# A change to a kernel

A Trainium2 kernel in Tile for eight cores. Each change is traced through the code before it is run; then its result is given, and at the end why.

## The inputs

From the reference program:

~~~python
D_MODEL = 1024
BATCH = 1
SEQ = 1024
DEPTH = 2
N_MIXERS = 2
GRID_W = 64
Q_BLOCK = 128
EPS = 1e-6
A_HEAD_DIM = 64
A_N_HEADS = D_MODEL // (2 * A_HEAD_DIM)
A_ROT = A_HEAD_DIM // 4
ROPE_THETA_1D = 500000.0
B_HEAD_DIM = 128
B_N_HEADS = D_MODEL // B_HEAD_DIM
B_N_KV = max(1, B_N_HEADS // 4)
B_GROUP = B_N_HEADS // B_N_KV
ROPE_THETA_AXIAL = 10000.0
D_FF = -(-8 * D_MODEL // (3 * 256)) * 256
N_A_LAYERS = (DEPTH + 1) // 2
N_B_LAYERS = DEPTH // 2
kernel_name = "hybrid_diffattn_axialgqa_adaln_encoder"
_drawn_inputs = setup_float32
def setup_float32(seed: int = 0) -> dict:
    key = jax.random.key(0)
    ks = jax.random.split(key, 24)
    f32 = jnp.float32
    D = D_MODEL
    nrm = lambda k, shape, s: jax.random.normal(k, shape, f32) * s
    b_qkv_out = B_N_HEADS * B_HEAD_DIM + 2 * B_N_KV * B_HEAD_DIM
    return {
        "x": nrm(ks[0], (BATCH, SEQ, D), 1.0),
        "c": nrm(ks[1], (BATCH, D), 1.0),
        "ada_w": nrm(ks[2], (DEPTH, D, 6 * D), 0.5 * D ** -0.5),
        "ada_b": nrm(ks[3], (DEPTH, 6 * D), 0.01),
        "norm1_g": 1.0 + nrm(ks[4], (DEPTH, D), 0.02),
        "norm2_g": 1.0 + nrm(ks[5], (DEPTH, D), 0.02),
        "a_w_qkv": nrm(ks[6], (N_A_LAYERS, D, 3 * D), D ** -0.5),
        "a_w_o": nrm(ks[7], (N_A_LAYERS, D, D), D ** -0.5),
        "a_lam_q1": nrm(ks[8], (N_A_LAYERS, A_HEAD_DIM), 0.1),
        "a_lam_k1": nrm(ks[9], (N_A_LAYERS, A_HEAD_DIM), 0.1),
        "a_lam_q2": nrm(ks[10], (N_A_LAYERS, A_HEAD_DIM), 0.1),
        "a_lam_k2": nrm(ks[11], (N_A_LAYERS, A_HEAD_DIM), 0.1),
        "a_subln_g": 1.0 + nrm(ks[12], (N_A_LAYERS, 2 * A_HEAD_DIM), 0.02),
        "b_w_qkv": nrm(ks[13], (N_B_LAYERS, D, b_qkv_out), D ** -0.5),
        "b_w_o": nrm(ks[14], (N_B_LAYERS, B_N_HEADS * B_HEAD_DIM, D), (B_N_HEADS * B_HEAD_DIM) ** -0.5),
        "b_qnorm_g": 1.0 + nrm(ks[15], (N_B_LAYERS, B_HEAD_DIM), 0.02),
        "b_knorm_g": 1.0 + nrm(ks[16], (N_B_LAYERS, B_HEAD_DIM), 0.02),
        "f_w_in": nrm(ks[17], (DEPTH, D, 2 * D_FF), D ** -0.5),
        "f_w_out": nrm(ks[18], (DEPTH, D_FF, D), D_FF ** -0.5),
        "final_g": 1.0 + nrm(ks[19], (D,), 0.02),
    }
def setup_float32(seed=0):
    import zlib
    import numpy as np
    out = dict(_drawn_inputs(seed))
    spreads = {}
    factors = {'ada_b': 3.309,
     'norm1_g': 8.0,
     'norm2_g': 6.912,
     'a_lam_q1': 6.535,
     'a_lam_k1': 8.0,
     'a_lam_q2': 64.0,
     'a_subln_g': 8.0,
     'b_qnorm_g': 8.0,
     'b_knorm_g': 8.0,
     'final_g': 8.307,
     'a_lam_k2': 8.0}
    for name, (base, spread) in spreads.items():
        noise = np.random.default_rng([zlib.crc32(name.encode()), seed]).standard_normal(out[name].shape)
        drawn = base * np.exp(spread * noise) if base else spread * noise
        out[name] = __import__('jax').numpy.asarray(drawn.astype(out[name].dtype))
    for name, factor in factors.items():
        out[name] = (out[name] * factor).astype(out[name].dtype)
    return out
def setup_inputs():
    return {k: jnp.asarray(v).astype(jnp.bfloat16) for k, v in setup_float32(0).items()}
~~~

## The kernel

This version passes the check below.

~~~python
import math
import ml_dtypes
import numpy as np
from concourse import bass, mybir
from concourse.kernels.custom_comms.mesh import (
    tile_mesh_allgather_device,
    tile_mesh_alltoall_device,
)
GROUPS = [list(range(8))]
S = 1024
D = 1024
P = 128
NT = 8
FF = 2816
EPS = 1e-6
LAM_INIT = [0.8 - 0.6 * math.exp(-0.3 * i) for i in range(2)]
F32 = mybir.dt.float32
F16 = mybir.dt.float16
BF16 = mybir.dt.bfloat16
F32R = mybir.dt.float32r
ENG = mybir.EngineType
ALU = mybir.AluOpType
ACTF = mybir.ActivationFunctionType
AX = mybir.AxisListType
RING = 11
def input_shard_spec():
    return {}
def _tables():
    t = np.arange(S)
    half = 8
    fr = 500000.0 ** (-np.arange(half, dtype=np.float32) / half)
    ang = t[:, None].astype(np.float32) * fr[None].astype(np.float32)
    c, s = np.cos(ang), np.sin(ang)
    ra = np.stack([np.concatenate([c, c], 1), np.concatenate([-s, s], 1)], 1)
    ra = ra.reshape(NT, P, 2, 16).transpose(1, 2, 0, 3).reshape(P, 2 * NT * 16)
    half = 32
    fr = 10000.0 ** (-np.arange(half, dtype=np.float32) / half)
    ar = (t // 64)[:, None].astype(np.float32) * fr[None].astype(np.float32)
    ac = (t % 64)[:, None].astype(np.float32) * fr[None].astype(np.float32)
    cb = np.concatenate([np.cos(ar), np.cos(ar), np.cos(ac), np.cos(ac)], 1)
    sb = np.concatenate([-np.sin(ar), np.sin(ar), -np.sin(ac), np.sin(ac)], 1)
    rb = np.concatenate([cb, sb], 1)
    return ra.astype(np.float32), rb.astype(np.float32)
def kernel(tc, ins, outs):
    nc = tc.nc
    out = outs[0]
    ra_np, rb_np = _tables()
    ra_d = nc.inline_tensor(ra_np, name="rope_a")
    rb_d = nc.inline_tensor(rb_np, name="rope_b")
    idh_d = nc.inline_tensor(np.eye(P, dtype=np.float16), name="ident_h")
    idb_d = nc.inline_tensor(np.eye(P).astype(ml_dtypes.bfloat16), name="ident_b")
    pid_s = nc.sync.partition_id()
    pid_a = nc.scalar.partition_id()
    V, A, G, T = nc.vector, nc.scalar, nc.gpsimd, nc.tensor
    import contextlib
    es = contextlib.ExitStack()
    with es:
        cst = es.enter_context(tc.sbuf_pool(name="cst", bufs=1))
        wring = es.enter_context(tc.sbuf_pool(name="wring", bufs=RING))
        psum = es.enter_context(tc.psum_pool(name="psum", bufs=1))
        def psA(name):
            return psum.tile([P, 1024], F32, name=name, tag="A", bufs=3)
        def psB(name, dt=F32, n=None):
            n = n or (512 if dt == F32 else 1024)
            return psum.tile([P, n], dt, name=name, tag="B", bufs=2)
        def after(a, b):
            tc.add_manual_dep(a.ins, b.ins.name, mybir.DependencyInfo(mybir.DependencyClass.Sync, mybir.DependencyReason.DATA), reason="order")
        def ordered():
            return tc.manual_schedule(engines={ENG.PE, ENG.DVE, ENG.Activation})
        gate_ins = [None]
        items = []
        def add_item(name, parts):
            items.append((name, parts))
        def wo_items(nm, w):
            for h in range(2):
                add_item(
                    f"{nm}{h}",
                    [
                        (
                            2 * q * 1024,
                            2 * 1024,
                            w[0][(h * 4 + 2 * q) * P : (h * 4 + 2 * q + 2) * P, :].rearrange("(k p) n -> p k n", p=P),
                        )
                        for q in range(2)
                    ],
                )
        def ffn_items(l):
            wi, w2 = ins["f_w_in"][l], ins["f_w_out"][l]
            def o_item(j):
                add_item(
                    f"f{l}_o{j}",
                    [
                        (2 * q * 1024, 2048, w2[j * 512 + q * 256 : j * 512 + (q + 1) * 256, :].rearrange("(k p) n -> p k n", p=P))
                        for q in range(2 if j < 5 else 1)
                    ],
                )
            for j in range(6):
                if j < 5:
                    for gu in range(2):
                        c0 = gu * FF + j * 512
                        add_item(
                            f"f{l}_{'gu'[gu]}{j}",
                            [
                                (4 * q * 512, 4 * 512, wi[q * 512 : (q + 1) * 512, c0 : c0 + 512].rearrange("(k p) n -> p k n", p=P))
                                for q in range(2)
                            ],
                        )
                else:
                    add_item(
                        f"f{l}_gu{j}",
                        [
                            (gu * 2048, 2048, wi[:, gu * FF + j * 512 : gu * FF + j * 512 + 256].rearrange("(k p) n -> p k n", p=P))
                            for gu in range(2)
                        ],
                    )
                if j:
                    o_item(j - 1)
            o_item(5)
        adw = ins["ada_w"]
        add_item("adar", [(0, 4096, adw[0][:, bass.ds(pid_s * 512 + 2048, 512)].rearrange("(k p) n -> p k n", p=P))])
        for h in range(2):
            add_item(f"ada1{h}", [(0, 3072, adw[1][:, bass.ds(pid_s * 768 + h * 384, 384)].rearrange("(k p) n -> p k n", p=P))])
        wo_items("woA", ins["a_w_o"])
        ffn_items(0)
        for c in (0, 1, 2):
            add_item(
                f"wb{c}",
                [
                    (4 * q * 512, 2048, ins["b_w_qkv"][0][q * 512 : (q + 1) * 512, c * 512 : (c + 1) * 512].rearrange("(k p) n -> p k n", p=P))
                    for q in range(2)
                ],
            )
        wo_items("woB", ins["b_w_o"])
        ffn_items(1)
        ring = {}
        nxt = [0]
        def prefetch(upto):
            while nxt[0] < min(upto, len(items)):
                name, parts = items[nxt[0]]
                t = wring.tile([P, 4096], BF16, name=name, tag="w")
                for off, ln, src in parts:
                    n = src.shape[2]
                    dma = nc.sync.dma_start(out=t[:, off : off + ln].rearrange("p (k n) -> p k n", n=n), in_=src)
                    if gate_ins[0] is not None:
                        after(dma, gate_ins[0])
                ring[name] = t
                nxt[0] += 1
        used = [0]
        def take(name):
            assert items[used[0]][0] == name, (items[used[0]][0], name)
            prefetch(used[0] + 1)
            used[0] += 1
            return ring[name]
        def ahead():
            prefetch(used[0] + RING)
        idh = cst.tile([P, P], F16, name="idh")
        idb = cst.tile([P, P], BF16, name="idb")
        idr = cst.tile([P, P], F32R, name="idr")
        vec = cst.tile([P, P], BF16, name="vec")
        cvec = cst.tile([16, P], BF16, name="cvec")
        wsrc = cst.tile([P, 512], F16, name="wsrc")
        V.memset(wsrc[:], 1.0)
        ones_h = cst.tile([P, P], F16, name="ones_h")
        rope_a = cst.tile([P, 2, NT, 16], F32, name="rope_a_s")
        rope_b = cst.tile([P, 2, P], F32, name="rope_b_s")
        lamv = cst.tile([P, 4, 64], BF16, name="lamv")
        gqk = cst.tile([P, 2, P], BF16, name="gqk")
        fin_g = cst.tile([P, D], BF16, name="fin_g")
        x_own = cst.tile([P, D], BF16, name="x_own")
        xres = cst.tile([P, D], F32, name="xres")
        mod0 = cst.tile([P, 48], F32, name="mod0")
        mod1 = cst.tile([P, 48], F32, name="mod1")
        vT = cst.tile([P, P], F32, name="vT")
        nhalf = cst.tile([P, 16], F32, name="nhalf")
        warm = cst.tile([P, 2], F32, name="warm")
        V.memset(ones_h[:], 1.0)
        V.memset(nhalf[:], -0.5)
        V.memset(warm[:], 0.0)
        A.dma_start(out=cvec[0:8, :], in_=ins["c"][0].rearrange("(k n) -> k n", n=P))
        A.dma_start(out=cvec[8:9, :], in_=ins["a_subln_g"][:, :])
        A.dma_start(out=idb[:], in_=idb_d[:, :])
        A.dma_start(out=vec[0:96, :], in_=ins["ada_b"][:, :].rearrange("l (b n) -> (l b) n", n=P))
        A.dma_start(out=vec[96:112, :], in_=ins["norm1_g"][:, :].rearrange("l (b n) -> (l b) n", n=P))
        A.dma_start(out=vec[112:128, :], in_=ins["norm2_g"][:, :].rearrange("l (b n) -> (l b) n", n=P))
        att = es.enter_context(contextlib.ExitStack())
        apool = att.enter_context(tc.sbuf_pool(name="apool", bufs=1))
        qk = apool.tile([P, NT, 256], F32R, name="qk")
        vv = apool.tile([P, NT, P], F16, name="vv")
        qT = apool.tile([P, S], F32R, name="qT")
        kT = apool.tile([P, S], F32R, name="kT")
        p1 = contextlib.ExitStack()
        xp = p1.enter_context(tc.sbuf_pool(name="xp", bufs=1))
        ada_u = xp.tile([P, 8, 256], BF16, name="ada_u")
        nc.sync.dma_start(out=ada_u[:], in_=adw[0][:, bass.ds(pid_s * 256, 256)].rearrange("(k p) n -> p k n", p=P))
        nc.sync.dma_start(out=x_own[:], in_=ins["x"][0][bass.ds(pid_s * P, P), :])
        wa = xp.tile([P, 8, 384], BF16, name="wa")
        for j in range(3):
            nc.sync.dma_start(
                out=wa[:, :, j * P : (j + 1) * P],
                in_=ins["a_w_qkv"][0][:, bass.ds(pid_s * P + j * D, P)].rearrange("(k p) n -> p k n", p=P),
            )
        xn = []
        def load_x(t):
            xt = xp.tile([P, D], BF16, name=f"xn{t}", tag="xn", bufs=5)
            d = nc.sync.dma_start(out=xt[:], in_=ins["x"][0, t * P : (t + 1) * P, :])
            if gate_ins[0] is not None:
                after(d, gate_ins[0])
            xn.append(xt)
        load_x(0)
        cps = psB("cps", BF16)
        T.transpose(cps[:, 0:9], cvec[0:9, :], idb[0:9, 0:9])
        cc = cst.tile([P, 9], F32, name="cc")
        V.tensor_copy(cc[:], cps[:, 0:9])
        th = cst.tile([P, 8], F32, name="th")
        V.tensor_scalar(out=th[:], in0=cc[:, 0:8], scalar1=-1.0, scalar2=87.0, op0=ALU.mult, op1=ALU.min)
        A.activation(th[:], th[:], ACTF.Exp)
        V.tensor_scalar(out=th[:], in0=th[:], scalar1=1.0, scalar2=None, op0=ALU.add)
        V.reciprocal(th[:], th[:])
        cond = cst.tile([P, 8], F16, name="cond")
        V.tensor_tensor(out=cond[:], in0=th[:], in1=cc[:, 0:8], op=ALU.mult)
        sub_g = cst.tile([P, 1], F32, name="sub_g")
        V.tensor_scalar(out=sub_g[:], in0=cc[:, 8:9], scalar1=1.0 - LAM_INIT[0], scalar2=None, op0=ALU.mult)
        vps = psB("vps", BF16)
        T.transpose(vps[:, 0:P], vec[:], idb[:])
        V.tensor_copy(vT[:], vps[:, 0:P])
        def matvec(ps, col, w, b):
            for k in range(8):
                T.matmul(ps[:, col : col + 1], lhsT=w[:, k, b * P : (b + 1) * P], rhs=cond[:, k : k + 1], start=(k == 0), stop=(k == 7))
        m1s = cst.tile([P, 3], F32, name="m1s")
        m1r = cst.tile([P, 8, 3], F32, name="m1r")
        junk = xp.tile([P, D], BF16, name="junk")
        A.activation(junk[:], x_own[:], ACTF.Square, accum_out=m1s[:, 2:3])
        mps = psB("mps")
        for b in range(2):
            matvec(mps, b, ada_u, b)
        V.tensor_copy(m1s[:, 0:2], mps[:, 0:2])
        with nc.named_scope("x_mod1"):
            tile_mesh_allgather_device(tc, m1r[:], m1s[:], "R p f -> S p R f", replica_groups=GROUPS)
        got1 = V.tensor_tensor(out=mod0[:, 0:16].rearrange("p (r f) -> p r f", f=2), in0=m1r[:, :, 0:2], in1=vT[:, 0:16].rearrange("p (r f) -> p r f", f=2), op=ALU.add)
        gate_ins[0] = got1
        rstd = cst.tile([P, 8], F32, name="rstd")
        ssq = cst.tile([P, 8], F32, name="ssq")
        V.tensor_scalar(out=ssq[:], in0=m1r[:, :, 2], scalar1=1.0 / D, scalar2=EPS, op0=ALU.mult, op1=ALU.add)
        G.tensor_tensor(out=rstd[:], in0=ssq[:], in1=nhalf[:, 0:8], op=ALU.pow)
        gs = cst.tile([P, 4, 8], F32, name="gs")
        def make_gs(i, mod, sc, gcol):
            V.scalar_tensor_tensor(out=gs[:, i, :], in0=mod[:, sc * 8 : sc * 8 + 8], scalar=1.0, in1=vT[:, gcol : gcol + 8], op0=ALU.add, op1=ALU.mult)
        make_gs(0, mod0, 1, 96)
        load_x(1)
        nc.sync.dma_start(out=idh[:], in_=idh_d[:, :])
        nc.sync.dma_start(out=rope_a[:], in_=ra_d[:, :].rearrange("p (a t f) -> p a t f", a=2, t=NT))
        load_x(2)
        for i, nm in enumerate(("a_lam_q1", "a_lam_k1", "a_lam_q2", "a_lam_k2")):
            nc.sync.dma_start(out=lamv[:, i, :], in_=ins[nm][0].partition_broadcast(P))
        for t in range(3, NT):
            load_x(t)
        xTs = [wring.tile([P, 2, S], F32R, name=f"xT{k}", tag="w") for k in range(4)]
        prefetch(RING - 4)
        gate_ins[0] = None
        nc.sync.dma_start(out=rope_b[:], in_=rb_d[bass.ds(pid_s * P, P), :].rearrange("p (a f) -> p a f", a=2))
        for i, nm in enumerate(("b_qnorm_g", "b_knorm_g")):
            nc.sync.dma_start(out=gqk[:, i, :], in_=ins[nm][0].partition_broadcast(P))
        nc.sync.dma_start(out=fin_g[:], in_=ins["final_g"][:].partition_broadcast(P))
        wah = xp.tile([P, 8, 384], F32R, name="wah")
        shb = xp.tile([P, 8, P], F16, name="shb")
        bias = xp.tile([P, 384], F32, name="bias")
        def x_tile(t):
            tp = psum.tile([P, 8, P], BF16, name="xtp", tag="A", bufs=3)
            for k in range(8):
                T.transpose(tp[:, k, :], xn[t][:, k * P : (k + 1) * P], idb[:])
            sl = slice(t * P, (t + 1) * P)
            for h in range(2):
                A.copy(xTs[2 + h][:, :, sl], tp[:, 4 + 2 * h : 6 + 2 * h, :])
                V.tensor_copy(xTs[h][:, :, sl], tp[:, 2 * h : 2 * h + 2, :])
        def qkv_tile(t):
            qp = qps[t]
            V.scalar_tensor_tensor(out=qk[:, t, :], in0=qp[:, 0:256], scalar=rstd[:, t : t + 1], in1=bias[:, 0:256], op0=ALU.mult, op1=ALU.add)
            V.scalar_tensor_tensor(out=vv[:, t, :], in0=qp[:, 256:384], scalar=rstd[:, t : t + 1], in1=bias[:, 256:384], op0=ALU.mult, op1=ALU.add)
            v4 = qk[:, t, :].rearrange("p (g f) -> p g f", f=64)
            r1 = xp.tile([P, 4, 16], F32, name="r1", bufs=2)
            r2 = xp.tile([P, 4, 16], F32, name="r2", bufs=2)
            cb = rope_a[:, 0, t : t + 1, :].to_broadcast([P, 4, 16])
            sb0 = rope_a[:, 1, t : t + 1, 0:8].to_broadcast([P, 4, 8])
            sb1 = rope_a[:, 1, t : t + 1, 8:16].to_broadcast([P, 4, 8])
            G.tensor_tensor(out=r1[:], in0=v4[:, :, 0:16], in1=cb, op=ALU.mult)
            G.tensor_tensor(out=r2[:, :, 0:8], in0=v4[:, :, 8:16], in1=sb0, op=ALU.mult)
            G.tensor_tensor(out=r2[:, :, 8:16], in0=v4[:, :, 0:8], in1=sb1, op=ALU.mult)
            G.tensor_tensor(out=v4[:, :, 0:16], in0=r1[:], in1=r2[:], op=ALU.add)
        def qk_T(t):
            qkp = psB("qkp")
            T.matmul(qkp[:, 0:P], lhsT=qk[:, t, 0:P], rhs=idr[:], start=True, stop=True)
            T.matmul(qkp[:, P : 2 * P], lhsT=qk[:, t, P:256], rhs=idr[:], start=True, stop=True)
            sl = slice(t * P, (t + 1) * P)
            A.activation(qT[:, sl], qkp[:, 0:P], ACTF.Copy, scale=0.125)
            A.copy(kT[:, sl], qkp[:, P : 2 * P])
        with ordered():
            x_tile(0)
            for k in range(8):
                if k % 3 == 2:
                    A.activation(wah[:, k, :], wa[:, k, :], ACTF.Copy, scale=gs[:, 0, k : k + 1])
                else:
                    V.tensor_scalar(out=wah[:, k, :], in0=wa[:, k, :], scalar1=gs[:, 0, k : k + 1], scalar2=None, op0=ALU.mult)
            A.copy(shb[:], mod0[:, 0:8].unsqueeze(2).to_broadcast([P, 8, P]))
            qps = {}
            def qkv_mm(t):
                qps[t] = psA("qp")
                for k in range(8):
                    T.matmul(qps[t][:, 0:384], lhsT=xTs[k // 2][:, k % 2, t * P : (t + 1) * P], rhs=wah[:, k, :], start=(k == 0), stop=(k == 7))
            qkv_mm(0)
            bps = psB("bps")
            for k in range(8):
                T.matmul(bps[:, 0:384], lhsT=shb[:, k, :], rhs=wa[:, k, :], start=(k == 0), stop=(k == 7))
            V.tensor_copy(bias[:], bps[:, 0:384])
            x_tile(1)
            for t in range(NT + 2):
                if t < NT:
                    qkv_tile(t)
                if t + 1 < NT:
                    qkv_mm(t + 1)
                if t + 2 < NT:
                    x_tile(t + 2)
                if t == 0:
                    V.tensor_copy(idr[:], idh[:])
                if t >= 2:
                    qk_T(t - 2)
        ldot = cst.tile([P, 2], F32, name="ldot")
        ljunk = cst.tile([P, 64], F32, name="ljunk")
        for i in range(2):
            V.tensor_tensor_reduce(out=ljunk[:], in0=lamv[:, 2 * i, :], in1=lamv[:, 2 * i + 1, :], scale=1.0, scalar=0.0, op0=ALU.mult, op1=ALU.add, accum_out=ldot[:, i : i + 1])
        lex = cst.tile([P, 2], F32, name="lex")
        A.activation(lex[:], ldot[:], ACTF.Exp)
        lam = cst.tile([P, 4], F32, name="lam")
        V.tensor_tensor(out=lam[:, 0:1], in0=lex[:, 0:1], in1=lex[:, 1:2], op=ALU.subtract)
        V.tensor_scalar(out=lam[:, 0:1], in0=lam[:, 0:1], scalar1=LAM_INIT[0], scalar2=None, op0=ALU.add)
        V.tensor_scalar(out=lam[:, 1:2], in0=lam[:, 0:1], scalar1=-1.0, scalar2=None, op0=ALU.mult)
        V.tensor_tensor(out=lam[:, 2:3], in0=lam[:, 0:1], in1=lam[:, 1:2], op=ALU.max)
        V.tensor_scalar(out=lam[:, 2:3], in0=lam[:, 2:3], scalar1=1.0, scalar2=None, op0=ALU.max)
        coef = cst.tile([P, 2], F32, name="coef")
        V.reciprocal(coef[:, 0:1], lam[:, 2:3])
        V.tensor_tensor(out=coef[:, 1:2], in0=lam[:, 1:2], in1=coef[:, 0:1], op=ALU.mult)
        idc = cst.tile([P, 2, P], F32, name="idc")
        for c in range(2):
            V.tensor_scalar(out=idc[:, c, :], in0=idh[:], scalar1=coef[:, c : c + 1], scalar2=None, op0=ALU.mult)
        lsq = cst.tile([P, 3], F32, name="lsq")
        V.tensor_tensor(out=lsq[:, 0:1], in0=coef[:, 0:1], in1=coef[:, 0:1], op=ALU.mult)
        V.tensor_scalar(out=lsq[:, 0:1], in0=lsq[:, 0:1], scalar1=EPS, scalar2=1e-30, op0=ALU.mult, op1=ALU.add)
        V.tensor_scalar(out=lsq[:, 1:2], in0=coef[:, 0:1], scalar1=1.8446742e19, scalar2=None, op0=ALU.mult)
        V.tensor_tensor(out=lsq[:, 1:2], in0=lsq[:, 1:2], in1=lsq[:, 1:2], op=ALU.mult)
        m2s = cst.tile([P, 10], F32, name="m2s")
        m2r = cst.tile([P, 8, 10], F32, name="m2r")
        tabC = cst.tile([P, 2, P], F32, name="tabC")
        tabS = cst.tile([P, 2, P], F32, name="tabS")
        p1.close()
        send = apool.tile([P, 8, P], F16, name="sendA")
        recv = cst.tile([P, 8, P], F16, name="recvA")
        apool = att.enter_context(tc.sbuf_pool(name="apool2", bufs=1, reuse_waits="tile"))
        shifts = [None, (mod0, 3), (mod1, 0), (mod1, 3)]
        def make_gate(pool, l, k):
            mod = (mod0, mod1)[l]
            base = (2, 5)[k] * 8
            gate = cst.tile([P, D], F32, name=f"gate{l}{k}", tag=f"gate{k}")
            dg = pool.tile([P, 8, P], F16, name="dg")
            for b in range(8):
                V.tensor_scalar(out=dg[:, b, :], in0=idh[:], scalar1=mod[:, base + b : base + b + 1], scalar2=None, op0=ALU.mult)
            for h in range(2):
                gp = psB("gp")
                T.matmul(gp[:], lhsT=ones_h[:], rhs=dg[:, 4 * h : 4 * h + 4, :].rearrange("p a b -> p (a b)"), start=True, stop=True)
                A.copy(gate[:, h * 512 : (h + 1) * 512], gp[:])
            return gate
        class Softmax:
            def __init__(self, pool, ncomp, q_of, k_of, idc):
                self.pool, self.ncomp, self.q_of, self.k_of, self.idc = pool, ncomp, q_of, k_of, idc
                self.sp, self.nm, self.Pc, self.dg, self.w, self.L = {}, {}, {}, {}, {}, {}
            def scores(self, i, c):
                if i >= NT:
                    return
                sp = psA("sp")
                for h in range(2):
                    T.matmul(sp[:, h * 512 : (h + 1) * 512], lhsT=self.q_of(c, i), rhs=self.k_of(c, h), start=True, stop=True)
                nm = self.pool.tile([P, 1], F32, name="nm", bufs=4)
                V.tensor_reduce(out=nm[:], in_=sp[:], axis=AX.X, op=ALU.max, negate=True)
                self.sp[i, c], self.nm[i, c] = sp, nm
            def exp(self, i, c):
                if i >= NT:
                    return
                pt = self.pool.tile([P, S], F16, name="pt", bufs=2 * self.ncomp + 2)
                L = self.pool.tile([P, 1], F32, name="L", bufs=4)
                A.activation(pt[:], self.sp[i, c][:], ACTF.Exp, bias=self.nm[i, c][:], scale=1.0, accum_out=L[:])
                self.Pc[i, c], self.L[i, c] = pt, L
            def diag(self, i, c):
                if i >= NT:
                    return
                rl = self.pool.tile([P, 1], F32, name="rl", bufs=4)
                V.reciprocal(rl[:], self.L[i, c][:])
                d = self.pool.tile([P, P], F16, name="dgc", bufs=4)
                G.tensor_scalar(out=d[:], in0=self.idc[c], scalar1=rl[:], scalar2=None, op0=ALU.mult)
                self.dg[i, c] = d
            def transposed(self, i, hh, eng):
                if hh == 0:
                    self.w[i] = self.pool.tile([P, 8, P], F16, name="wT", bufs=2)
                tp = psB("tp")
                for kk in range(4):
                    k = hh * 4 + kk
                    for c in range(self.ncomp):
                        T.matmul(tp[:, kk * P : (kk + 1) * P], lhsT=self.Pc[i, c][:, k * P : (k + 1) * P], rhs=self.dg[i, c][:], start=(c == 0), stop=(c == self.ncomp - 1))
                dst = self.w[i][:, hh * 4 : hh * 4 + 4, :].rearrange("p a b -> p (a b)")
                if eng == "A":
                    A.copy(dst, tp[:])
                else:
                    V.tensor_copy(dst, tp[:])
        smA = Softmax(
            apool, 2,
            lambda c, i: qT[c * 64 : (c + 1) * 64, i * P : (i + 1) * P],
            lambda c, h: kT[c * 64 : (c + 1) * 64, h * 512 : (h + 1) * 512],
            [idc[:, c, :] for c in range(2)],
        )
        ohs = {}
        def pv_A(i):
            op = psB("op")
            for k in range(8):
                T.matmul(op[:, 0:P], lhsT=smA.w[i][:, k, :], rhs=vv[:, k, :], start=(k == 0), stop=(k == 7))
            oc = apool.tile([P, P], F32, name="oc", bufs=3)
            V.tensor_copy(oc[:], op[:, 0:P])
            ohs[i] = [None, oc, None]
        def subln(i):
            oc = ohs[i][1]
            os_ = apool.tile([P, 4], F32, name="os", bufs=3)
            oj = apool.tile([P, P], F32, name="oj", bufs=2)
            A.activation(oj[:], oc[:], ACTF.Square, accum_out=os_[:, 0:1])
            G.tensor_scalar(out=os_[:, 1:2], in0=os_[:, 0:1], scalar1=1.0 / P, scalar2=lsq[:, 0:1], op0=ALU.mult, op1=ALU.add)
            G.tensor_tensor(out=os_[:, 2:3], in0=os_[:, 1:2], in1=nhalf[:, 0:1], op=ALU.pow)
            (V if i == NT - 1 else G).tensor_scalar(out=os_[:, 3:4], in0=os_[:, 0:1], scalar1=lsq[:, 1:2], scalar2=None, op0=ALU.is_le)
            ohs[i][0] = os_
        def out_A(i):
            os_, oc, _ = ohs[i]
            oh = ohs[i][2] = apool.tile([P, P], F16, name="oh", bufs=2)
            V.tensor_scalar(out=oh[:], in0=oc[:], scalar1=os_[:, 2:3], scalar2=os_[:, 3:4], op0=ALU.mult, op1=ALU.mult)
        def tr_A(i):
            otp = psB("otp", F16)
            T.transpose(otp[:, 0:P], ohs[i][2][:], idh[:])
            ohs[i][1] = otp
        def send_A(i):
            otp = ohs[i][1]
            A.activation(send[:, i, :], otp[:, 0:P], ACTF.Copy, scale=sub_g[:, 0:1])
        def mods(i):
            mp = psB("mps2")
            if i < 2:
                w = ring["adar"] if i else take("adar")
                for b in range(2):
                    matvec(mp, b, w[:].rearrange("p (k n) -> p k n", n=512), 2 * i + b)
                V.tensor_copy(m2s[:, 2 * i : 2 * i + 2], mp[:, 0:2])
            else:
                w = take(f"ada1{i - 2}")
                for b in range(3):
                    matvec(mp, b, w[:, 0:3072].rearrange("p (k n) -> p k n", n=384), b)
                V.tensor_copy(m2s[:, 4 + 3 * (i - 2) : 7 + 3 * (i - 2)], mp[:, 0:3])
            ahead()
        with ordered():
            smA.scores(0, 0)
            smA.scores(0, 1)
            smA.exp(0, 0)
            smA.scores(1, 0)
            mods(0)
            mods(1)
            smA.diag(0, 0)
            smA.exp(0, 1)
            smA.diag(0, 1)
            for i in range(NT + 2):
                smA.exp(i + 1, 0)
                smA.scores(i + 1, 1)
                smA.diag(i + 1, 0)
                if 1 <= i <= NT:
                    subln(i - 1)
                if i < NT:
                    smA.transposed(i, 0, "A")
                smA.exp(i + 1, 1)
                if i < NT:
                    smA.transposed(i, 1, "V")
                smA.scores(i + 2, 0)
                if i >= 2:
                    tr_A(i - 2)
                    send_A(i - 2)
                smA.diag(i + 1, 1)
                if i < NT:
                    pv_A(i)
                if 1 <= i <= NT:
                    out_A(i - 1)
                if i < 2:
                    mods(i + 2)
                if i == 2:
                    with nc.named_scope("x_mod2"):
                        tile_mesh_allgather_device(tc, m2r[:], m2s[:], "R p f -> S p R f", replica_groups=GROUPS)
        V.tensor_tensor(out=mod0[:, 16:48].rearrange("p (r f) -> p r f", f=4), in0=m2r[:, :, 0:4], in1=vT[:, 16:48].rearrange("p (r f) -> p r f", f=4), op=ALU.add)
        V.tensor_tensor(out=mod1[:].rearrange("p (r f) -> p r f", f=6), in0=m2r[:, :, 4:10], in1=vT[:, 48:96].rearrange("p (r f) -> p r f", f=6), op=ALU.add)
        make_gs(1, mod0, 4, 112)
        make_gs(2, mod1, 1, 104)
        make_gs(3, mod1, 4, 120)
        V.tensor_copy(xres[:], x_own[:])
        with nc.named_scope("x_oA"):
            tile_mesh_alltoall_device(tc, recv[:], send[:], replica_groups=GROUPS)
        g00 = make_gate(apool, 0, 0)
        A.activation(warm[:, 0:1], recv[:, 0, 0:1], ACTF.Silu)
        att.close()
        rows = es.enter_context(tc.sbuf_pool(name="rows", bufs=1))
        CH = [(0, 512), (512, 256), (768, 256)]
        KORD = (0, 4, 1, 5, 2, 6, 3, 7)
        def keep_warm(n):
            wp = psB("wp")
            for _ in range(n):
                T.matmul(wp[:], lhsT=ones_h[:], rhs=wsrc[:], start=True, stop=True)
        class Row:
            def __init__(self, last=False):
                self.tmps = []
                self.st = rows.tile([P, 6], F32, name="st", bufs=2)
                self.xr = xres if last else rows.tile([P, D], F32R, name="xr", bufs=2)
            def chunk(self, j, ps, gate):
                c0, n = CH[j]
                sl = slice(c0, c0 + n)
                tmp = rows.tile([P, 512], F32, name="tmp", bufs=3)
                V.tensor_tensor(out=tmp[:, 0:n], in0=ps[:, sl], in1=gate[:, sl], op=ALU.mult)
                V.tensor_tensor(out=self.xr[:, sl], in0=xres[:, sl], in1=tmp[:, 0:n], op=ALU.add)
                jk = rows.tile([P, 512], F16, name="jk", bufs=2)
                A.activation(jk[:, 0:n], self.xr[:, sl], ACTF.Square, accum_out=self.st[:, j : j + 1])
                self.tmps.append((sl, tmp[:, 0:n]))
            def commit(self):
                for sl, tmp in self.tmps:
                    G.tensor_tensor(out=xres[:, sl], in0=xres[:, sl], in1=tmp, op=ALU.add)
            def rstd32(self):
                st = self.st
                V.tensor_scalar(out=st[:, 3:4], in0=st[:, 0:1], scalar1=st[:, 1:2], scalar2=D * EPS, op0=ALU.add, op1=ALU.add)
                V.tensor_tensor(out=st[:, 4:5], in0=st[:, 3:4], in1=st[:, 2:3], op=ALU.add)
                G.tensor_tensor(out=st[:, 5:6], in0=st[:, 4:5], in1=nhalf[:, 0:1], op=ALU.pow)
                return st[:, 5:6]
            def norm_T(self, gi):
                r = self.rstd32()
                mod, m = shifts[gi]
                self.commit()
                dr = rows.tile([P, P], F32R, name="dr", bufs=2)
                V.tensor_scalar(out=dr[:], in0=idr[:], scalar1=r, scalar2=32.0, op0=ALU.mult, op1=ALU.mult)
                tps = [psB("ntp") for _ in range(2)]
                ht = rows.tile([P, 8, P], F16, name="ht", bufs=2)
                for kk in range(4):
                    for hh in range(2):
                        k = hh * 4 + kk
                        T.matmul(tps[hh][:, kk * P : (kk + 1) * P], lhsT=self.xr[:, k * P : (k + 1) * P], rhs=dr[:], start=True, stop=True)
                for kk in range(4):
                    for hh in range(2):
                        k = hh * 4 + kk
                        g_, s_ = gs[:, gi, k : k + 1], mod[:, m * 8 + k : m * 8 + k + 1]
                        src = tps[hh][:, kk * P : (kk + 1) * P]
                        if hh == 0:
                            V.tensor_scalar(out=ht[:, k, :], in0=src, scalar1=g_, scalar2=s_, op0=ALU.mult, op1=ALU.add)
                        else:
                            A.activation(ht[:, k, :], src, ACTF.Identity, scale=g_, bias=s_)
                return ht
        def out_proj(nm, rc, gate):
            row = Row()
            yp = psA("yp")
            ws = [take(f"{nm}{hh}") for hh in range(2)]
            for j, (c0, n) in enumerate(CH):
                for k in range(8):
                    T.matmul(yp[:, c0 : c0 + n], lhsT=rc[:, k, :], rhs=ws[k // 4][:, (k % 4) * 1024 + c0 : (k % 4) * 1024 + c0 + n], start=(k == 0), stop=(k == 7))
                row.chunk(j, yp, gate)
            ahead()
            return row
        def ffn(l, row, gate, mid=None):
            ht = row.norm_T(1 + 2 * l)
            yp = psA("fy")
            row2 = Row(last=(l == 1))
            def first(j):
                gp = psA("gu")
                n = 512 if j < 5 else 256
                if j < 5:
                    for gu in range(2):
                        w = take(f"f{l}_{'gu'[gu]}{j}")
                        for k in KORD:
                            T.matmul(gp[:, gu * 512 : gu * 512 + 512], lhsT=ht[:, k, :], rhs=w[:, k * 512 : (k + 1) * 512], start=(k == 0), stop=(k == 7))
                        ahead()
                else:
                    w = take(f"f{l}_gu{j}")
                    for gu in range(2):
                        for k in range(8):
                            T.matmul(gp[:, gu * 512 : gu * 512 + 256], lhsT=ht[:, k, :], rhs=w[:, gu * 2048 + k * 256 : gu * 2048 + (k + 1) * 256], start=(k == 0), stop=(k == 7))
                    ahead()
                sg = rows.tile([P, 512], F32, name="sg", bufs=2)
                A.activation(sg[:, 0:n], gp[:, 0:n], ACTF.Silu)
                ah = rows.tile([P, 512], F16, name="ah", bufs=2)
                V.tensor_tensor(out=ah[:, 0:n], in0=gp[:, 512 : 512 + n], in1=sg[:, 0:n], op=ALU.mult)
                return ah
            def transposed(j, ah):
                nk = 4 if j < 5 else 2
                tp = psB("ftp", F16)
                for k in range(nk):
                    T.transpose(tp[:, k * P : (k + 1) * P], ah[:, k * P : (k + 1) * P], idh[:])
                at = rows.tile([P, 512], F16, name="at", bufs=2)
                V.tensor_copy(at[:, 0 : nk * P], tp[:, 0 : nk * P])
                return at
            def second(j, at, w, h):
                nk = 4 if j < 5 else 2
                for k in range(nk):
                    T.matmul(yp[:, h * 512 : (h + 1) * 512], lhsT=at[:, k * P : (k + 1) * P], rhs=w[:, k * 1024 + h * 512 : k * 1024 + (h + 1) * 512], start=(j == 0 and k == 0), stop=(j == 5 and k == nk - 1))
            prev = None
            for j in range(6):
                ah = first(j)
                if j == 1 and mid is not None:
                    mid()
                if prev is not None:
                    at = transposed(j - 1, prev)
                    w = take(f"f{l}_o{j - 1}")
                    second(j - 1, at, w, 0)
                    if j < 5:
                        second(j - 1, at, w, 1)
                        ahead()
                prev = ah
            at5 = transposed(5, prev)
            w5 = take(f"f{l}_o5")
            second(5, at5, w5, 0)
            row2.chunk(0, yp, gate)
            second(4, at, w, 1)
            second(5, at5, w5, 1)
            ahead()
            row2.chunk(1, yp, gate)
            row2.chunk(2, yp, gate)
            return row2
        rowA = out_proj("woA", recv, g00)
        def tables():
            for i, sc in enumerate((P ** -0.5, 1.0)):
                V.scalar_tensor_tensor(out=tabC[:, i, :], in0=rope_b[:, 0, :], scalar=sc, in1=gqk[:, i, :], op0=ALU.mult, op1=ALU.mult)
                gv = gqk[:, i, :].rearrange("p (r h f) -> p r h f", r=2, h=2)
                sv = rope_b[:, 1, :].rearrange("p (r h f) -> p r h f", r=2, h=2)
                ov = tabS[:, i, :].rearrange("p (r h f) -> p r h f", r=2, h=2)
                for h in range(2):
                    V.scalar_tensor_tensor(out=ov[:, :, h, :], in0=sv[:, :, h, :], scalar=sc, in1=gv[:, :, 1 - h, :], op0=ALU.mult, op1=ALU.mult)
        with contextlib.ExitStack() as gpx:
            gpl = gpx.enter_context(tc.sbuf_pool(name="gpl", bufs=1))
            g01 = make_gate(gpl, 0, 1)
            rowA2 = ffn(0, rowA, g01, mid=tables)
        bp = contextlib.ExitStack()
        bpool = bp.enter_context(tc.sbuf_pool(name="bpool", bufs=1))
        PAY = 384
        sendB = bpool.tile([P, 8, PAY], F16, name="sendB")
        recvB = bpool.tile([P, 8, PAY], F16, name="recvB")
        ht = rowA2.norm_T(2)
        held = []
        for c in (0, 1, 2):
            w = take(f"wb{c}")
            qp = psA("bq")
            for k in KORD:
                T.matmul(qp[:, 0:512], lhsT=ht[:, k, :], rhs=w[:, k * 512 : (k + 1) * 512], start=(k == 0), stop=(k == 7))
            nh = 2 if c == 2 else 4
            ti = 1 if c == 2 else 0
            if c == 2:
                for g in range(2):
                    src = qp[:, 256 + g * P : 256 + (g + 1) * P]
                    A.copy(sendB[:, 4 * g : 4 * g + 4, 256:384], src.unsqueeze(1).to_broadcast([P, 4, P]))
            ms = bpool.tile([P, 12], F32, name="ms", bufs=2)
            sq = bpool.tile([P, P], F32, name="sq", bufs=2)
            for a in range(nh):
                A.activation(sq[:], qp[:, a * P : (a + 1) * P], ACTF.Square, accum_out=ms[:, a : a + 1])
            V.tensor_scalar(out=ms[:, 4 : 4 + nh], in0=ms[:, 0:nh], scalar1=1.0 / P, scalar2=EPS, op0=ALU.mult, op1=ALU.add)
            G.tensor_tensor(out=ms[:, 8 : 8 + nh], in0=ms[:, 4 : 4 + nh], in1=nhalf[:, 0:nh], op=ALU.pow)
            t1 = bpool.tile([P, 4, P], F32, name="t1", bufs=2)
            t2 = bpool.tile([P, 4, P], F32, name="t2", bufs=2)
            qv = qp[:, 0 : nh * P].rearrange("p (a b) -> p a b", b=P)
            V.tensor_tensor(out=t1[:, 0:nh, :], in0=qv, in1=tabC[:, ti : ti + 1, :].to_broadcast([P, nh, P]), op=ALU.mult)
            qs = qv.rearrange("p a (r h f) -> p a r h f", r=2, h=2)
            to = t2[:, 0:nh, :].rearrange("p a (r h f) -> p a r h f", r=2, h=2)
            for h in range(2):
                tb = tabS[:, ti, :].rearrange("p (r h f) -> p r h f", r=2, h=2)[:, :, h, :]
                V.tensor_tensor(out=to[:, :, :, h, :], in0=qs[:, :, :, 1 - h, :], in1=tb.unsqueeze(1).to_broadcast([P, nh, 2, 32]), op=ALU.mult)
            qh = bpool.tile([P, 4, P], F32R, name="qh", bufs=2)
            V.tensor_tensor(out=qh[:, 0:nh, :], in0=t1[:, 0:nh, :], in1=t2[:, 0:nh, :], op=ALU.add)
            tp = psB("btp")
            for a in range(nh):
                dq = bpool.tile([P, P], F32R, name="dq", bufs=4)
                V.tensor_scalar(out=dq[:], in0=idr[:], scalar1=ms[:, 8 + a : 9 + a], scalar2=None, op0=ALU.mult)
                T.matmul(tp[:, a * P : (a + 1) * P], lhsT=qh[:, a, :], rhs=dq[:], start=True, stop=True)
            if c == 2:
                for g in range(2):
                    A.copy(sendB[:, 4 * g : 4 * g + 4, 128:256], tp[:, g * P : (g + 1) * P].unsqueeze(1).to_broadcast([P, 4, P]))
            else:
                A.copy(sendB[:, 4 * c : 4 * c + 4, 0:P], tp[:, 0:512].rearrange("p (a b) -> p a b", b=P))
        A.activation(warm[:, 0:1], sendB[:, 0, 128:129], ACTF.Exp, scale=0.0)
        with nc.named_scope("x_qkvB"):
            tile_mesh_alltoall_device(tc, recvB[:], sendB[:], replica_groups=GROUPS)
        send2 = bpool.tile([P, 8, P], F16, name="send2")
        recv2 = bpool.tile([P, 8, P], F16, name="recv2")
        smB = Softmax(
            bpool, 1,
            lambda c, i: recvB[:, i, 0:P],
            lambda c, h: recvB[:, 4 * h : 4 * h + 4, P : 2 * P],
            [idr[:].bitcast(F32)],
        )
        def pv_B(i):
            op = psB("opb")
            for k in range(8):
                T.matmul(op[:, 0:P], lhsT=recvB[:, k, 256:384], rhs=smB.w[i][:, k, :], start=(k == 0), stop=(k == 7))
            A.copy(send2[:, i, :], op[:, 0:P])
        with ordered():
            seen = V.tensor_copy(warm[:, 1:2], recvB[:, 0, 0:1])
            gate_ins[0] = seen
            ahead()
            gate_ins[0] = None
            smB.scores(0, 0)
            smB.scores(1, 0)
            smB.exp(0, 0)
            for i in range(NT + 2):
                smB.exp(i + 1, 0)
                if i < NT:
                    smB.diag(i, 0)
                smB.scores(i + 2, 0)
                if 1 <= i <= NT:
                    smB.transposed(i - 1, 0, "A")
                    smB.transposed(i - 1, 1, "V")
                if i >= 2:
                    pv_B(i - 2)
        with nc.named_scope("x_oB"):
            tile_mesh_alltoall_device(tc, recv2[:], send2[:], replica_groups=GROUPS)
        g10 = make_gate(bpool, 1, 0)
        A.activation(warm[:, 0:1], recv2[:, 0, 0:1], ACTF.Silu)
        rowB = out_proj("woB", recv2, g10)
        bp.close()
        with contextlib.ExitStack() as gpx:
            gpl = gpx.enter_context(tc.sbuf_pool(name="gpl2", bufs=1))
            g11 = make_gate(gpl, 1, 1)
            rowB2 = ffn(1, rowB, g11)
        r = rowB2.rstd32()
        fin = es.enter_context(tc.sbuf_pool(name="fin", bufs=1))
        fo = fin.tile([P, D], BF16, name="fo")
        allo = fin.tile([P, 8, D], BF16, name="allo")
        r32 = rows.tile([P, 1], F32, name="r32")
        V.tensor_scalar(out=r32[:], in0=r, scalar1=32.0, scalar2=None, op0=ALU.mult)
        V.scalar_tensor_tensor(out=fo[:], in0=xres[:], scalar=r32[:], in1=fin_g[:], op0=ALU.mult, op1=ALU.mult)
        with nc.named_scope("x_out"):
            tile_mesh_allgather_device(tc, allo[:], fo[:], "R p f -> S p R f", replica_groups=GROUPS)
        for h in range(2):
            nc.sync.dma_start(out=out[0].rearrange("(r p) f -> p r f", p=P)[:, 4 * h : 4 * h + 4, :], in_=allo[:, 4 * h : 4 * h + 4, :])
~~~

## The check

Each version is built for the chip and then run in the instruction-level simulator with its race detector on. The run must end, and the outputs must be finite and agree with the reference within bounds. A version can fail by a data race, a semaphore race, a deadlock, NaN or inf, wrong values, a read of memory that it has not written, or a refusal by the build. The simulator fills memory that was never written with NaN and refuses most reads of bytes that still belong to an earlier tile. Tile gives a tile its slot at its first write; tiles of one tag take their slots in the order in which the code first writes them, while other ready work may be reordered; a deadlock over slots is found when the kernel is built.

## Change 1, to the kernel above

~~~diff
--- before.py
+++ after.py
@@ -191,6 +191,8 @@
         p1 = contextlib.ExitStack()
         xp = p1.enter_context(tc.sbuf_pool(name="xp", bufs=1))
         ada_u = xp.tile([P, 8, 256], BF16, name="ada_u")
+        spx = contextlib.ExitStack()
+        spx.enter_context(tc.manual_schedule(engines={ENG.SP}))
         nc.sync.dma_start(out=ada_u[:], in_=adw[0][:, bass.ds(pid_s * 256, 256)].rearrange("(k p) n -> p k n", p=P))
         nc.sync.dma_start(out=x_own[:], in_=ins["x"][0][bass.ds(pid_s * P, P), :])
         wa = xp.tile([P, 8, 384], BF16, name="wa")
@@ -207,6 +209,7 @@
                 after(d, gate_ins[0])
             xn.append(xt)
         load_x(0)
+        spx.close()
         cps = psB("cps", BF16)
         T.transpose(cps[:, 0:9], cvec[0:9, :], idb[0:9, 0:9])
         cc = cst.tile([P, 9], F32, name="cc")
@@ -246,6 +249,7 @@
         def make_gs(i, mod, sc, gcol):
             V.scalar_tensor_tensor(out=gs[:, i, :], in0=mod[:, sc * 8 : sc * 8 + 8], scalar=1.0, in1=vT[:, gcol : gcol + 8], op0=ALU.add, op1=ALU.mult)
         make_gs(0, mod0, 1, 96)
+        spx.enter_context(tc.manual_schedule(engines={ENG.SP}))
         load_x(1)
         nc.sync.dma_start(out=idh[:], in_=idh_d[:, :])
         nc.sync.dma_start(out=rope_a[:], in_=ra_d[:, :].rearrange("p (a t f) -> p a t f", a=2, t=NT))
@@ -261,6 +265,7 @@
         for i, nm in enumerate(("b_qnorm_g", "b_knorm_g")):
             nc.sync.dma_start(out=gqk[:, i, :], in_=ins[nm][0].partition_broadcast(P))
         nc.sync.dma_start(out=fin_g[:], in_=ins["final_g"][:].partition_broadcast(P))
+        spx.close()
         wah = xp.tile([P, 8, 384], F32R, name="wah")
         shb = xp.tile([P, 8, P], F16, name="shb")
         bias = xp.tile([P, 384], F32, name="bias")
@@ -302,6 +307,31 @@
                     V.tensor_scalar(out=wah[:, k, :], in0=wa[:, k, :], scalar1=gs[:, 0, k : k + 1], scalar2=None, op0=ALU.mult)
             A.copy(shb[:], mod0[:, 0:8].unsqueeze(2).to_broadcast([P, 8, P]))
             qps = {}
+            def lambdas():
+                ldot = cst.tile([P, 2], F32, name="ldot")
+                ljunk = cst.tile([P, 64], F32, name="ljunk")
+                for i in range(2):
+                    V.tensor_tensor_reduce(out=ljunk[:], in0=lamv[:, 2 * i, :], in1=lamv[:, 2 * i + 1, :], scale=1.0, scalar=0.0, op0=ALU.mult, op1=ALU.add, accum_out=ldot[:, i : i + 1])
+                lex = cst.tile([P, 2], F32, name="lex")
+                A.activation(lex[:], ldot[:], ACTF.Exp)
+                lam = cst.tile([P, 4], F32, name="lam")
+                V.tensor_tensor(out=lam[:, 0:1], in0=lex[:, 0:1], in1=lex[:, 1:2], op=ALU.subtract)
+                V.tensor_scalar(out=lam[:, 0:1], in0=lam[:, 0:1], scalar1=LAM_INIT[0], scalar2=None, op0=ALU.add)
+                V.tensor_scalar(out=lam[:, 1:2], in0=lam[:, 0:1], scalar1=-1.0, scalar2=None, op0=ALU.mult)
+                V.tensor_tensor(out=lam[:, 2:3], in0=lam[:, 0:1], in1=lam[:, 1:2], op=ALU.max)
+                V.tensor_scalar(out=lam[:, 2:3], in0=lam[:, 2:3], scalar1=1.0, scalar2=None, op0=ALU.max)
+                coef = cst.tile([P, 2], F32, name="coef")
+                V.reciprocal(coef[:, 0:1], lam[:, 2:3])
+                V.tensor_tensor(out=coef[:, 1:2], in0=lam[:, 1:2], in1=coef[:, 0:1], op=ALU.mult)
+                idc = cst.tile([P, 2, P], F32, name="idc")
+                for c in range(2):
+                    V.tensor_scalar(out=idc[:, c, :], in0=idh[:], scalar1=coef[:, c : c + 1], scalar2=None, op0=ALU.mult)
+                lsq = cst.tile([P, 3], F32, name="lsq")
+                V.tensor_tensor(out=lsq[:, 0:1], in0=coef[:, 0:1], in1=coef[:, 0:1], op=ALU.mult)
+                V.tensor_scalar(out=lsq[:, 0:1], in0=lsq[:, 0:1], scalar1=EPS, scalar2=1e-30, op0=ALU.mult, op1=ALU.add)
+                V.tensor_scalar(out=lsq[:, 1:2], in0=coef[:, 0:1], scalar1=1.8446742e19, scalar2=None, op0=ALU.mult)
+                V.tensor_tensor(out=lsq[:, 1:2], in0=lsq[:, 1:2], in1=lsq[:, 1:2], op=ALU.mult)
+                return coef, lsq, idc
             def qkv_mm(t):
                 qps[t] = psA("qp")
                 for k in range(8):
@@ -321,31 +351,10 @@
                     x_tile(t + 2)
                 if t == 0:
                     V.tensor_copy(idr[:], idh[:])
+                if t == 3:
+                    coef, lsq, idc = lambdas()
                 if t >= 2:
                     qk_T(t - 2)
-        ldot = cst.tile([P, 2], F32, name="ldot")
-        ljunk = cst.tile([P, 64], F32, name="ljunk")
-        for i in range(2):
-            V.tensor_tensor_reduce(out=ljunk[:], in0=lamv[:, 2 * i, :], in1=lamv[:, 2 * i + 1, :], scale=1.0, scalar=0.0, op0=ALU.mult, op1=ALU.add, accum_out=ldot[:, i : i + 1])
-        lex = cst.tile([P, 2], F32, name="lex")
-        A.activation(lex[:], ldot[:], ACTF.Exp)
-        lam = cst.tile([P, 4], F32, name="lam")
-        V.tensor_tensor(out=lam[:, 0:1], in0=lex[:, 0:1], in1=lex[:, 1:2], op=ALU.subtract)
-        V.tensor_scalar(out=lam[:, 0:1], in0=lam[:, 0:1], scalar1=LAM_INIT[0], scalar2=None, op0=ALU.add)
-        V.tensor_scalar(out=lam[:, 1:2], in0=lam[:, 0:1], scalar1=-1.0, scalar2=None, op0=ALU.mult)
-        V.tensor_tensor(out=lam[:, 2:3], in0=lam[:, 0:1], in1=lam[:, 1:2], op=ALU.max)
-        V.tensor_scalar(out=lam[:, 2:3], in0=lam[:, 2:3], scalar1=1.0, scalar2=None, op0=ALU.max)
-        coef = cst.tile([P, 2], F32, name="coef")
-        V.reciprocal(coef[:, 0:1], lam[:, 2:3])
-        V.tensor_tensor(out=coef[:, 1:2], in0=lam[:, 1:2], in1=coef[:, 0:1], op=ALU.mult)
-        idc = cst.tile([P, 2, P], F32, name="idc")
-        for c in range(2):
-            V.tensor_scalar(out=idc[:, c, :], in0=idh[:], scalar1=coef[:, c : c + 1], scalar2=None, op0=ALU.mult)
-        lsq = cst.tile([P, 3], F32, name="lsq")
-        V.tensor_tensor(out=lsq[:, 0:1], in0=coef[:, 0:1], in1=coef[:, 0:1], op=ALU.mult)
-        V.tensor_scalar(out=lsq[:, 0:1], in0=lsq[:, 0:1], scalar1=EPS, scalar2=1e-30, op0=ALU.mult, op1=ALU.add)
-        V.tensor_scalar(out=lsq[:, 1:2], in0=coef[:, 0:1], scalar1=1.8446742e19, scalar2=None, op0=ALU.mult)
-        V.tensor_tensor(out=lsq[:, 1:2], in0=lsq[:, 1:2], in1=lsq[:, 1:2], op=ALU.mult)
         m2s = cst.tile([P, 10], F32, name="m2s")
         m2r = cst.tile([P, 8, 10], F32, name="m2r")
         tabC = cst.tile([P, 2, P], F32, name="tabC")
~~~

### Trace

1. The diff, hunk by hunk.
   - Hunk 1 opens `tc.manual_schedule(engines={ENG.SP})` through `spx`, ahead of the `ada_u` DMA.
   - Hunk 2 closes it after `load_x(0)`. Inside are the `ada_u`, `x_own`, three `wa` and `xn0` loads.
   - Hunk 3 opens it again before `load_x(1)`.
   - Hunk 4 closes it after the `fin_g` load. Inside are `xn1` to `xn7` (tag "xn", `bufs=5`), `idh`, `rope_a`, `lamv`, `prefetch(RING - 4)` (tag "w", 11 slots), `rope_b`, `gqk` and `fin_g`.
   - Hunk 5 adds `lambdas()`, with tiles `ldot`, `ljunk`, `lex`, `lam`, `coef`, `idc` and `lsq` in `cst`.
   - Hunk 6 calls it at `t == 3` inside `ordered()` and removes the same lines from after the loop.

2. First region. `ada_u`, `x_own`, `wa` and `xn0` are first tiles of their pools, and `gate_ins[0]` is still None there. No load in this region waits on a slot or on compute. Keeping SP in program order costs nothing here, so hunks 1 and 2 close. `spx` is an ExitStack that is closed and then entered again; Python permits that.

3. Names and sources for the moved block. `lambdas()` returns `coef, lsq, idc` and the caller binds the same names; later readers are `smA` (`idc[:, c, :]`) and `subln` (`lsq[:, 0:1]`, `lsq[:, 1:2]`), both after the loop. The inputs are `lamv` and `idh`. `lamv` is loaded after `load_x(2)` and `idh` after `load_x(1)`, both ahead of `load_x(3)` on SP, and neither load needs a released slot. `xn1` to `xn4` occupy the second to fifth slots. No read of unwritten data arises.

4. Could the moved block stall the ordered engines? On DVE at t = 3 the sequence is two `tensor_tensor_reduce`, then a subtract that waits for the ACT `Exp` on `lex`. On ACT that `Exp` stands after the copies of `x_tile(5)` and before those of `qk_T(1)`. It waits only for `ldot`, which DVE produces earlier in its own order. ACT's preceding `x_tile(5)` copies need nothing from `lambdas()`. There is no loop between DVE and ACT. The arithmetic and operands are unchanged, all in SBUF, so hunks 5 and 6 add no illegal operand. Closed.

5. Second region, SP order as written: `xn1`, `idh`, `rope_a`, `xn2`, four `lamv`, `xn3`, `xn4`, `xn5`, `xn6`, `xn7`, then seven ring tiles, then `rope_b`, `gqk`, `fin_g`. With `RING = 11`, `prefetch(7)` covers `adar`, `ada10`, `ada11`, `woA0`, `woA1`, `f0_g0` and `f0_u0`. Under the new scheduling block SP must take these in that order. Before the change, the ring DMAs were free to be scheduled ahead of a blocked `xn` load.

6. When can `xn5` to `xn7` start? `xp.tile([P, D], BF16, name=f"xn{t}", tag="xn", bufs=5)` gives five slots, filled by `xn0` to `xn4`. `xn5` needs `xn0` released, whose only readers are `T.transpose(tp[:, k, :], xn[t][:, k * P : (k + 1) * P], idb[:])` in `x_tile(0)`. `xn6` needs the transposes of `x_tile(1)`, and `xn7` those of `x_tile(2)`.

7. Is `xn5` already stuck? The transposes of `x_tile(0)` are the first PE work of the ordered region. They need `xn0`, `idb` and a PSUM tile of tag "A", which has three slots and no holder yet. They write no "w" tile. So they run, `xn0` is released, and `xn5` loads. This suspicion closes on the transposes standing before any `xTs` access.

8. Now `xn6`. PE order in the region, from the code, is `x_tile(0)` transposes, `qkv_mm(0)`, the `bps` matmuls, `x_tile(1)` transposes. `ordered()` names `ENG.PE`, so `x_tile(1)` cannot pass `qkv_mm(0)`. `qkv_mm(0)` reads `lhsT=xTs[k // 2][:, k % 2, t * P : (t + 1) * P]`, so all four `xT` tiles must have been written by the copies of `x_tile(0)`.

9. When do the `xT` tiles get slots? They are named by `wring.tile([P, 2, S], F32R, name=f"xT{k}", tag="w")` before `prefetch(RING - 4)`, but that call reserves nothing; a slot comes at the first write. The first writes are `A.copy(xTs[2 + h][:, :, sl], ...)` and `V.tensor_copy(xTs[h][:, :, sl], ...)` in `x_tile(0)`, which the code writes after the prefetch DMAs. Tiles of one tag are first written in code order. So `xT2`, `xT0`, `xT3` and `xT1` come after the first writes of all seven ring tiles.

10. Does the free space save it? Seven plus four is 11, exactly the ring, so space is never short. The order within the tag still holds: `x_tile(0)`'s copies follow the first DMA into `f0_u0`, the seventh tile. That DMA sits on SP behind `xn6` and `xn7`.

11. Following the chain round:
   - the load of `xn6` waits for the `x_tile(1)` transposes (release of `xn1`);
   - those wait on PE behind `qkv_mm(0)`;
   - `qkv_mm(0)` waits for the `x_tile(0)` copies into `xTs`;
   - those copies wait for the seven prefetch tiles' first writes (tag "w" order);
   - those writes wait on SP behind `xn6`.

   The chain returns to its start. Without the SP block the last link was absent, since the ring DMAs depend only on `gate_ins[0]`, that is `got1`, and could be scheduled before `xn5`.

12. Could another link be loose? `got1` precedes the region and depends on the `x_mod1` gather alone, so the gate is not in the loop. A sixth or seventh `xn` slot would be needed to free `xn6`, but `bufs=5` is unchanged. The prefetch call lies between the two `spx` lines, and it issues on `nc.sync`, so it is covered by `ENG.SP`. The `wah` scaling on DVE and ACT follows the stuck copies and adds nothing that breaks the loop.

13. Remaining places. `rope_b`, `gqk` and `fin_g` follow the prefetch on SP and are read much later, in `tables()` and at the end; they are only victims. `idr` at t = 0 reads `idh`, whose load precedes `xn3`. Later prefetches through `ahead()` are outside the SP block, since `spx.close()` comes before `wah`.

14. Weighing. The moved lambda block is sound. The SP ordering produces a cycle between the "xn" slots, PE order and the first-write order of tag "w". It holds on every schedule that honours the two orders and is met while the build assigns slots, before any value is computed. The forecast is a deadlock over slots found by the build.

Verdict before the run: it deadlocks (chance of passing: 9 in 100).

### Result

The version deadlocked.

~~~text
concourse.bass_interp.DeadlockException: Deadlock detected!
Tile xn6_229 (needed by I-230, InstDMACopy from kernel.py::207) is waiting for a slot of tag 'xn' of pool 'xp' (bufs=5); all of that tag's slots are held by xn1_213, xn2_217, xn3_223, xn4_225, xn5_227.
If the tiles on a line above must be live at the same time, raise bufs= for their tag or give some of them another tag.
Core 0, ins I-232, InstDMACopy from kernel.py::207 deadlocked waiting for instruction I-230, InstDMACopy from kernel.py::207 to start in instruction I-232
Core 0, ins I-238, InstDMACopy from kernel.py::143 deadlocked waiting for instruction I-232, InstDMACopy from kernel.py::207 to start in instruction I-238
Core 0, ins I-240, InstDMACopy from kernel.py::143 deadlocked waiting for instruction I-238, InstDMACopy from kernel.py::143 to start in instruction I-240
Core 0, ins I-242, InstDMACopy from kernel.py::143 deadlocked waiting for instruction I-240, InstDMACopy from kernel.py::143 to start in instruction I-242
Core 0, ins I-248, InstDMACopy from kernel.py::143 deadlocked waiting for instruction I-244, InstDMACopy from kernels/tile_own_3
~~~

## Trying a fix

Step 11 found this cycle: I-230 is the load of xn6_229, blocked by xn1 to xn5; I-232 (xn7), then prefetch loads I-238 onward, queue behind it. The message is cut. Seven slots let xn5, xn6 start fresh and xn7 take xn0's slot, keeping SP order.

~~~diff
--- before.py
+++ after.py
@@ -204,5 +204,5 @@
         xn = []
         def load_x(t):
-            xt = xp.tile([P, D], BF16, name=f"xn{t}", tag="xn", bufs=5)
+            xt = xp.tile([P, D], BF16, name=f"xn{t}", tag="xn", bufs=7)
             d = nc.sync.dma_start(out=xt[:], in_=ins["x"][0, t * P : (t + 1) * P, :])
             if gate_ins[0] is not None:
~~~

With seven slots only xn7 waits, for the transposes of x_tile(0), which need no ring tile; the message shows that xn0 was already released that way. The seven prefetch loads then start and the xT tiles take the last four ring slots. The price is 4 KiB more per partition in xp, against a rough total near 180 KiB of 208. Staging inside the gathers is not printed, and a fault in the lambda block could still show. Chance of passing: 88 in 100.

The patched version passed the check.

The pass bears out that two more slots break the cycle; the patched version was not run on a chip. The patch cures the fault, keeps the SP order and gives up 4 KiB per partition. "only xn7 waits" holds for slots alone: `xn1` to `xn6` still wait for `got1`. "The seven prefetch loads" are seven tiles filled by eleven DMAs. Moving `prefetch(RING - 4)` ahead of `load_x(5)` is another place; no run tested it.

## Why change 1 failed

The rule that decides the case is that tiles of one tag are first written in code order, whatever space is free. It makes the copies into `xTs` wait for loads that the second `manual_schedule(engines={ENG.SP})` holds in line. That half of the chain is read from the code and the tile rule; the printed message shows the SP half.

Before the change the same five slots were safe because nothing kept SP in order, so the ring DMAs could go ahead of a blocked `xn` load.

On a chip. The build stops while the instructions are being ordered, so no program exists and nothing reaches a chip.

The trace in hindsight. Steps 8 to 11 decided it, and they hold.

Step 12 is imprecise in "A sixth or seventh `xn` slot would be needed to free `xn6`": a sixth slot alone frees `xn6`, but then `xn7` waits for `xn1` and the prefetch still sits behind it. Seven slots suffice, as the patched version shows, since `xn7` then needs `xn0`, which step 7 shows is released early. Step 12 is also wrong that `got1` depends on the `x_mod1` gather alone, since it reads `vT` too; `vT` is outside the loop as well. Step 2's "first tiles of their pools" does not fit `x_own`, which follows other tiles of `cst`; what counts is that each of those loads takes a fresh slot.

Step 7's claim that `xn5` gets its slot is settled by the message, which lists it as a holder. The soundness of the moved `lambdas()` block is supported by the patched version, which keeps that block and changes `bufs` alone.

To carry over. When a change forces one queue's DMAs into program order, check each load that must wait for a slot against every later load on that queue. Ask whether the reader that frees the slot depends, through engine order or through the first-write order of another tag, on one of those later loads.
